# A change to a kernel

A Trainium2 kernel in Tile. Each change is traced through the code before it is run; then its result is given, and at the end why.

## The inputs

From the reference program:

~~~python
D_MODEL = 1024
BATCH = 1
SEQ = 1024
DEPTH = 1
N_BRANCHES = 4
BRANCH_WIDTH = 512
RMS_EPS = 1e-6
S5_GROUP = 16
S5_GROUPS = BRANCH_WIDTH // S5_GROUP
S5_STATE = 64
S5_DT_MIN = 1e-3
S5_DT_MAX = 1e-1
POOL_WINDOWS = (2, 4, 8, 16)
POOL_GROUP = BRANCH_WIDTH // len(POOL_WINDOWS)
SCONV_WIDTH = 3
MLSTM_HEADS = 4
MLSTM_HEAD_DIM = BRANCH_WIDTH // MLSTM_HEADS
MLSTM_CONV_WIDTH = 4
MLSTM_CHUNK = 64
MLSTM_F_BIAS_LO = 3.0
MLSTM_F_BIAS_HI = 6.0
IN_SIZES = (BRANCH_WIDTH, BRANCH_WIDTH,
            BRANCH_WIDTH, BRANCH_WIDTH,
            BRANCH_WIDTH, BRANCH_WIDTH, BRANCH_WIDTH, BRANCH_WIDTH,
            2 * BRANCH_WIDTH, BRANCH_WIDTH, BRANCH_WIDTH, MLSTM_HEADS, MLSTM_HEADS, BRANCH_WIDTH,
            N_BRANCHES * D_MODEL)
N_IN = sum(IN_SIZES)
kernel_name = 'hybrid_s5_pool_sconv_mlstm_gated_parallel'
_first_inputs = setup_inputs
_narrow_inputs = setup_inputs
~~~

The reference program's inputs, by name, type and shape:

~~~text
x: float32 [1, 1024, 1024]
norm_pre_w: float32 [1, 1024]
norm_post_w: float32 [1, 1024]
w_in: float32 [1, 1024, 10760]
s5_A_re: float32 [1, 32, 64]
s5_A_im: float32 [1, 32, 64]
s5_log_dt: float32 [1, 32]
s5_B_re: float32 [1, 32, 64, 16]
s5_B_im: float32 [1, 32, 64, 16]
s5_C_re: float32 [1, 32, 16, 64]
s5_C_im: float32 [1, 32, 16, 64]
s5_D: float32 [1, 512]
s5_w_glu: float32 [1, 512, 512]
pool_w: float32 [1, 4, 128, 128]
pool_scale: float32 [1, 512]
sconv_w: float32 [1, 3, 512]
mlstm_conv_w: float32 [1, 4, 1024]
mlstm_b_i: float32 [1, 4]
mlstm_b_f: float32 [1, 4]
mlstm_norm_w: float32 [1, 512]
w_branch: float32 [1, 4, 512, 1024]
w_out: float32 [1, 1024, 1024]
~~~

## The kernel

This version passes the check below. Parts that the changes do not touch are left out, as marked.

~~~python
import math
from contextlib import ExitStack
import concourse.bass as bass
import concourse.tile as tile
from concourse import mybir
from concourse._compat import with_exitstack
from concourse.masks import make_identity
F32 = mybir.dt.float32
F32R = mybir.dt.float32r
I32 = mybir.dt.int32
AF = mybir.ActivationFunctionType
ALU = mybir.AluOpType
PSUM = bass.MemoryType.PSUM
DRAM = bass.MemoryType.DRAM
P = 128
T = 1024
D = 1024
W = 512
HALF = 512
EPS = 1e-6
C_S5U, C_S5Z, C_PU, C_PZ = 0, 512, 1024, 1536
C_SX, C_SB, C_SC, C_SZ = 2048, 2560, 3072, 3584
C_QK, C_V, C_O, C_IF, C_MZ, C_G = 4096, 5120, 5632, 6144, 6152, 6664
AHEAD = 100
WARM = 24
J = 2
O_LOADS = {2: (0, 1), 3: (2, 3), 4: (4, 5), 5: (6,), 6: (7,)}
S5_TICKS = 6
ROT_TICKS = 4
GATES = tuple((b, d) for b in (3, 0, 1, 2) for d in (0, 2, 4, 6))
EARLY = ((0,), (1,), (2, 3), (4, 5))
ORDER = (3, 0, 1, 2)
PACE = 2
DMA_SCRATCH = 1024
CFG = {"wr": 5, "w": 8, "ws": 3, "u": 3, "g": 12, "m": 4, "mm": 5, "sd": 3, "g2": 17}
MAGIC = 12582912.0
# ... lines 37 to 39 left out
TWO_PI = 2.0 * math.pi
# ... lines 41 to 43 left out
ATANH = [1.0 / (2 * k + 1) for k in range(9)]
class Kern:
    def __init__(self, ctx, tc, io):
        self.ctx, self.tc, self.nc, self.io = ctx, tc, tc.nc, io
        self.n = 0
    def nm(self, s):
        self.n += 1
        return f"{s}_{self.n}"
    def setup(self):
        tc, nc, ctx = self.tc, self.nc, self.ctx
        pool = lambda name, bufs=1, **kw: ctx.enter_context(tc.tile_pool(name=name, bufs=bufs, **kw))
        self.const = pool("const")
        self.bp = pool("blk", 14)
        self.wp = Tags(pool("wp"), CFG)
        self.gp = Tags(pool("gp"), CFG)
# ... lines 59 to 61 left out
        self.g2 = None
        self.latest = {}
        self.sides = []
        self.ident = self.const.tile([P, P], F32, name="ident")
        make_identity(nc, self.ident)
        self.tri = self.const.tile([P, P], F32, name="tri")
        nc.gpsimd.memset(self.tri, 1.0)
        nc.gpsimd.affine_select(out=self.tri, in_=self.tri, pattern=[[1, P]], compare_op=ALU.is_ge,
                                fill=0.0, base=0, channel_multiplier=-1)
        warm = self.const.tile([P, 1], F32, name="warm")
        nc.vector.memset(warm, 1.0)
        nc.scalar.activation(out=warm, in_=warm, func=AF.Sqrt)
        d = lambda name, shape: self.dr.tile(shape, F32, name=name)
        self.vscr, self.oscr = d("vscr", [T, W]), d("oscr", [T, W])
# ... lines 76 to 82 left out
    def blk(self, shape, dt, name):
        return self.bp.tile(shape, dt, tag="blk", name=self.nm(name))
    def slot(self, name, shape=(P, HALF), dt=F32, two=False):
        if two:
            return self.g2.tile(list(shape), dt, tag="g2", name=self.nm(name))
        return self.gp.tile(list(shape), dt, tag="g", name=self.nm(name))
    def stage(self, name, shape=(P, HALF), dt=F32):
        return self.gp.tile(list(shape), dt, tag="m", name=self.nm(name))
    def u(self, name, shape=(P, HALF)):
        return self.wp.tile(list(shape), F32, tag="u", name=self.nm(name))
    def bank(self, name, shape=(P, HALF)):
        return self.mmp.tile(list(shape), F32, tag="mm", name=self.nm(name))
    def side(self, shape, name):
        return self.sdp.tile(shape, F32, tag="sd", name=self.nm(name))
    def tick(self, n=1):
        for _ in range(n):
            self.sides = [g for g in self.sides if next(g, self) is not self]
    def behind(self):
        c = ExitStack()
        for ins in self.latest.values():
            c.enter_context(self.tc.issue_after(ins.ins))
        return c
    def late(self, chain):
        while True:
            with self.behind():
                if next(chain, self) is self:
                    return
            yield
    def drain(self):
        while self.sides:
            self.tick()
    def ahead(self):
        return self.tc.high_priority(AHEAD)
    def split(self, src, hi, lo, hi_eng="act", lo_eng="pool"):
        nc = self.nc
        if hi_eng == "act":
            nc.scalar.activation(out=hi, in_=src, func=AF.Copy)
        else:
            nc.vector.tensor_copy(out=hi, in_=src)
        eng = nc.gpsimd if lo_eng == "pool" else nc.vector
        eng.tensor_tensor(out=lo, in0=src, in1=hi.bitcast(F32), op=ALU.subtract)
    def wsplit(self, src, kt=4):
        hi = self.wp.tile([P, kt, P], F32R, tag="w", name=self.nm("whi"))
        lo = self.wp.tile([P, kt, P], F32R, tag="w", name=self.nm("wlo"))
        self.split(src, hi, lo)
        return hi, lo
    def wraw(self, src, kt=4):
        raw = self.wp.tile([P, kt, P], F32, tag="wr", name=self.nm("raw"))
        self.nc.sync.dma_start(out=raw, in_=src.rearrange("(k p) c -> p k c", p=P))
        return raw
    def wload(self, src, kt=4):
        return self.wsplit(self.wraw(src, kt), kt)
    def mm3(self, out, w, x, kt=4, more=False):
        n, last = 0, 3 * kt - 1
        for a, b in ((w[0], x[0]), (w[0], x[1]), (w[1], x[0])):
            for k in range(kt):
                ins = self.nc.tensor.matmul(out=out, lhsT=a(k), rhs=b(k), start=(n == 0 and not more), stop=(n == last),
                                            skip_group_check=more)
                n += 1
        return ins
    @staticmethod
    def ks(pair):
        return tuple((lambda k, t=t: t[:, k, :]) for t in pair)
    def strassen(self, c1, c2, dest, func=AF.Copy, left=None, right=None):
        nc = self.nc
        w = self.io["w_in"][0] if left is None else left
        B = right or self.B
        tt = nc.vector.tensor_tensor
        raw = {}
        with self.ahead():
            for k in (1, 2):
                for i, c in ((1, c1), (2, c2)):
                    raw[i, k] = self.wraw(w[(k - 1) * HALF:k * HALF, c:c + P])
        def prod(src, key, name, ps=None):
            with self.ahead():
                wt = self.wsplit(src)
            more = ps is not None
            if not more:
                ps = self.bank(name)
            self.main = self.latest["pe"] = self.mm3(ps, self.ks(wt), self.ks(B[key]), more=more)
            self.tick()
            return ps
        def put(i, hf, ps, other=None, op=ALU.add):
            with self.ahead():
                out, view = dest(i, hf)
                if other is None:
                    self.latest["act"] = nc.scalar.activation(out=out, in_=view(ps), func=func)
                    return
                a, b = (other, ps) if op == ALU.subtract else (ps, other)
                self.latest["dve"] = tt(out=out, in0=view(a), in1=view(b), op=op)
                if func != AF.Copy:
                    nc.scalar.activation(out=out, in_=out, func=func)
        def add(name, a, b):
            with self.ahead():
                t = self.u(name)
                self.latest["dve"] = tt(out=t, in0=a, in1=b, op=ALU.add)
            return t
        def s_tile(name, a, b, op):
            with self.ahead():
                t = self.wp.tile([P, 4, P], F32, tag="ws", name=self.nm(name))
                tt(out=t, in0=a, in1=b, op=op)
            return t
        pa = prod(raw[1, 1], "11", "p1")
        with self.ahead():
            p1 = self.u("p1")
            self.latest["act"] = nc.scalar.activation(out=p1, in_=pa, func=AF.Copy)
        s3 = s_tile("s3", raw[1, 1], raw[2, 1], ALU.subtract)
        pc = prod(s3, "t3", "p7")
        s1 = s_tile("s1", raw[2, 1], raw[2, 2], ALU.add)
        s2 = s_tile("s2", s1, raw[1, 1], ALU.subtract)
        s4 = s_tile("s4", raw[1, 2], s2, ALU.subtract)
        u2 = add("u2", prod(s2, "t2", "p6"), p1)
        u3 = add("u3", pc, u2)
        prod(raw[1, 2], "21", "p2", pa)
        put(0, 0, pa)
        pe = prod(s1, "t1", "p5")
        put(1, 1, pe, u3)
        put(1, 0, prod(raw[2, 2], "t4", "p4"), u3, ALU.subtract)
        prod(s4, "22", "p3", pe)
        put(0, 1, pe, u2)
    def rstd(self, pool, ssq, n, inv, tag):
        nc = self.nc
        v = pool.tile([P, n], F32, tag=tag + "v", name=self.nm("rv"))
        r = pool.tile([P, n], F32, tag=tag + "r", name=self.nm("rr"))
        t = pool.tile([P, n], F32, tag=tag + "t", name=self.nm("rt"))
        nc.vector.tensor_scalar(out=v, in0=ssq, scalar1=inv, scalar2=EPS, op0=ALU.mult, op1=ALU.add)
        nc.scalar.activation(out=t, in_=v, func=AF.Sqrt)
        nc.vector.reciprocal(out=r, in_=t)
        if n == 1:
            nc.vector.scalar_tensor_tensor(out=t, in0=r, scalar=v, in1=r, op0=ALU.mult, op1=ALU.mult)
        else:
            nc.vector.tensor_tensor(out=t, in0=r, in1=r, op=ALU.mult)
            nc.vector.tensor_tensor(out=t, in0=t, in1=v, op=ALU.mult)
        nc.vector.tensor_scalar(out=t, in0=t, scalar1=-0.5, scalar2=1.5, op0=ALU.mult, op1=ALU.add)
        nc.vector.tensor_tensor(out=r, in0=r, in1=t, op=ALU.mult)
        return r
    def phase0(self):
        nc, io = self.nc, self.io
        x, wpre = io["x"], io["norm_pre_w"]
        names = ("11", "12", "21", "22")
        self.B = {n: (self.blk([P, 4, HALF], F32R, "bh" + n), self.blk([P, 4, HALF], F32R, "bl" + n)) for n in names}
        self.wv, self.wo = [], []
        wb = self.blk([P, D], F32, "wpre")
        self.warm_up()
        xs = {}
        def load(t, parts):
            xs[t] = self.blk([P, 2, D], F32, "x")
            n = D // parts
            for i in range(parts):
                nc.sync.dma_start(out=xs[t][:, 0, i * n:(i + 1) * n], in_=x[0, t * P:(t + 1) * P, i * n:(i + 1) * n])
        E = mybir.EngineType
        with self.tc.manual_schedule(engines={E.SP, E.Activation, E.DVE, E.Pool}):
            load(0, 2)
            nc.sync.dma_start(out=wb, in_=wpre.partition_broadcast(P))
            raw = [self.wp.tile([P, HALF], F32, tag="wr" if k < 4 else "ws", name=self.nm("raw")) if k < 7 else self.u("raw")
                   for k in range(8)]
            hl = []
            for k in range(8):
                alloc = (lambda n: self.slot(n, dt=F32R, two=True)) if k < 6 else (lambda n: self.stage(n, dt=F32R))
                hl.append((alloc("o2h"), alloc("o2l")))
            self.wv = hl
            def fetch(k):
                nc.sync.dma_start(out=raw[k], in_=io["w_in"][0, k * P:(k + 1) * P, C_V:C_V + HALF])
            def hi(k):
                nc.scalar.activation(out=hl[k][0], in_=raw[k], func=AF.Copy)
            def lo(k, eng):
                eng.tensor_tensor(out=hl[k][1], in0=raw[k], in1=hl[k][0].bitcast(F32), op=ALU.subtract)
            ve, po = nc.vector, nc.gpsimd
            for k in range(4):
                fetch(k)
            load(1, 1)
            for k in range(4, 8):
                fetch(k)
            self.norm(0, xs[0], wb)
            for k in range(3):
                hi(k)
            lo(0, po)
            lo(1, ve)
            self.turn(0, xs[0])
            hi(3)
            lo(2, po)
            lo(3, ve)
            self.norm(1, xs[1], wb)
            for k in range(4, 8):
                hi(k)
                lo(k, po if k % 2 == 0 else ve)
            self.turn(1, xs[1])
        for t in range(2, 8):
            load(t, 1)
            self.norm(t, xs[t], wb)
            self.turn(t, xs[t])
    def warm_up(self):
        nc = self.nc
        z = self.u("z")
        nc.vector.memset(z, 0.0)
        ps = self.bank("warm")
        for _ in range(WARM):
            nc.tensor.matmul(out=ps, lhsT=z[:, 0:P].bitcast(mybir.dt.bfloat16)[:, 0:P], rhs=z.bitcast(mybir.dt.bfloat16)[:, 0:HALF], start=True, stop=True)
    def norm(self, t, xh, wb):
        nc = self.nc
        xt, hn = xh[:, 0, :], xh[:, 1, :]
        ssq = self.const.tile([P, 1], F32, name=self.nm("ssq"))
        if t == 0:
            sq = self.const.tile([P, 2], F32, name="ssq2")
            for i in range(2):
                c = slice(i * HALF, (i + 1) * HALF)
                nc.scalar.activation(out=hn[:, c], in_=xt[:, c], func=AF.Square, accum_out=sq[:, i:i + 1])
            nc.vector.tensor_tensor(out=ssq, in0=sq[:, 0:1], in1=sq[:, 1:2], op=ALU.add)
        else:
            nc.scalar.activation(out=hn, in_=xt, func=AF.Square, accum_out=ssq)
        r = self.rstd(self.const, ssq, 1, 1.0 / D, f"p0{t % 2}")
        for i in range(2):
            c = slice(i * HALF, (i + 1) * HALF)
            nc.vector.scalar_tensor_tensor(out=hn[:, c], in0=xt[:, c], scalar=r, in1=wb[:, c], op0=ALU.mult, op1=ALU.mult)
    def turn(self, t, xh):
        nc = self.nc
        hn = xh[:, 1, :]
        for kk in range(2):
            ps = self.side([P, 4, P], "tp")
            for k in range(4):
                c = (kk * 4 + k) * P
                nc.tensor.transpose(out=ps[:, k, :], in_=hn[:, c:c + P], identity=self.ident)
            bh, bl = self.B[f"{kk + 1}{t // 4 + 1}"]
            s = slice((t % 4) * P, (t % 4 + 1) * P)
            nc.scalar.activation(out=bh[:, :, s], in_=ps, func=AF.Copy)
            nc.vector.tensor_tensor(out=bl[:, :, s], in0=ps, in1=bh[:, :, s].bitcast(F32), op=ALU.subtract)
    def wload_o2(self, c0, k, alloc):
        nc = self.nc
        raw = self.wp.tile([P, HALF], F32, tag="wr", name=self.nm("raw"))
        nc.sync.dma_start(out=raw, in_=self.io["w_in"][0, k * P:(k + 1) * P, c0:c0 + HALF])
        hi, lo = alloc("o2h"), alloc("o2l")
        self.split(raw, hi, lo)
        return hi, lo
    def proj_o2(self, ws, t):
        ps = self.bank("o2")
        s = slice((t % 4) * P, (t % 4 + 1) * P)
        hh, hl = ((lambda k, i=i: self.B[f"{k // 4 + 1}{t // 4 + 1}"][i][:, k % 4, s]) for i in range(2))
        n = 0
        for k0 in (0, 4):
            for a, wi in ((hh, 0), (hl, 0), (hh, 1)):
                for k in range(k0, k0 + 4):
                    self.latest["pe"] = self.nc.tensor.matmul(out=ps, lhsT=a(k), rhs=ws[k][wi], start=(n == 0), stop=(n == 23))
                    n += 1
        return ps
    def combos(self):
        nc = self.nc
        B = self.B
        for key in ("t2", "t3", "t1"):
            B[key] = (self.blk([P, 4, HALF], F32R, "bh" + key), self.blk([P, 4, HALF], F32R, "bl" + key))
        t2s = []
        f = lambda key, i, k: B[key][i][:, k, :].bitcast(F32)
        sub = lambda eng, o, a, b, op=ALU.subtract: eng.tensor_tensor(out=o, in0=a, in1=b, op=op)
        full = {}
        for k in range(4):
            ve, pe = nc.vector, nc.gpsimd
            t1 = self.slot("t1f", two=True)
            tmp = self.slot("tmpf", two=True)
            sub(ve, t1, f("12", 0, k), f("11", 0, k))
            sub(pe, tmp, f("12", 1, k), f("11", 1, k))
            sub(ve, t1, t1, tmp, ALU.add)
            t2 = self.slot("t2f", two=True)
            sub(ve, t2, f("22", 0, k), t1)
            sub(ve, t2, t2, f("22", 1, k), ALU.add)
            t3 = self.slot("t3f", two=True)
            tmp = self.slot("tmpf", two=True)
            sub(pe, t3, f("22", 0, k), f("12", 0, k))
            sub(pe, tmp, f("22", 1, k), f("12", 1, k))
            sub(ve, t3, t3, tmp, ALU.add)
            for key, t in (("t2", t2), ("t3", t3), ("t1", t1)):
                self.split(t, B[key][0][:, k, :], B[key][1][:, k, :], lo_eng="dve" if key == "t2" else "pool")
            full[k] = t2
        return full
    def combos_last(self, full):
        nc, B = self.nc, self.B
        del B["12"]
        B["t4"] = (self.blk([P, 4, HALF], F32R, "bht4"), self.blk([P, 4, HALF], F32R, "blt4"))
        f = lambda key, i, k: B[key][i][:, k, :].bitcast(F32)
        for k in range(4):
            t = full[k]
            nc.vector.tensor_tensor(out=t, in0=t, in1=f("21", 0, k), op=ALU.subtract)
            nc.vector.tensor_tensor(out=t, in0=t, in1=f("21", 1, k), op=ALU.subtract)
            self.split(t, B["t4"][0][:, k, :], B["t4"][1][:, k, :], lo_eng="dve")
    def load_vectors(self):
        nc, io = self.nc, self.io
        rows = self.const.tile([52, P], F32, name="vrows")
        nc.sync.dma_start(out=rows[0:32, :], in_=io["mlstm_conv_w"][0].rearrange("k (t c) -> (k t) c", c=P))
        nc.sync.dma_start(out=rows[32:44, :], in_=io["sconv_w"][0].rearrange("k (t c) -> (k t) c", c=P))
        nc.sync.dma_start(out=rows[44:48, :], in_=io["pool_scale"][0].rearrange("(t c) -> t c", c=P))
        nc.sync.dma_start(out=rows[48:52, :], in_=io["mlstm_norm_w"][0].rearrange("(t c) -> t c", c=P))
        ps = self.side([P, 512], "vps")
        nc.tensor.transpose(out=ps[:, 0:52], in_=rows, identity=self.ident[0:52, 0:52])
        self.vec = self.const.tile([P, 52], F32, name="vec")
        nc.vector.tensor_copy(out=self.vec, in_=ps[:, 0:52])
    def if_weights(self):
        nc = self.nc
        raw = self.u("ifraw", (P, 8, 8))
        nc.sync.dma_start(out=raw, in_=self.io["w_in"][0, :, C_IF:C_IF + 8].rearrange("(k p) c -> p k c", p=P))
        self.wif = self.const.tile([P, 8 * 16 + 112], F32R, name="wif")
        nc.gpsimd.memset(self.wif.bitcast(F32), 0.0)
        w = self.wif[:, 0:P].rearrange("p (k c) -> p k c", c=16)
        nc.vector.tensor_copy(out=w[:, :, 0:8], in_=raw)
        nc.vector.tensor_tensor(out=w[:, :, 8:16], in0=raw, in1=w[:, :, 0:8].bitcast(F32), op=ALU.subtract)
    def if_proj(self):
        nc = self.nc
        self.ifsb = []
        for hf in range(2):
            ps = self.bank("ifp")
            n = 0
            for i in range(2):
                for k in range(8):
                    nc.tensor.matmul(out=ps, lhsT=self.wif[:, k * 16:k * 16 + P], rhs=self.B[f"{k // 4 + 1}{hf + 1}"][i][:, k % 4, :],
                                     start=(n == 0), stop=(n == 15))
                    n += 1
# ... lines 396 to 398 left out
    def mlstm_gates(self):
        nc, io = self.nc, self.io
        ct = lambda shape, name: self.const.tile(shape, F32, name=name)
        tp = self.side([P, 8, 16], "iftp")
        for c in range(8):
            nc.tensor.transpose(out=tp[:, c, :], in_=self.ifsb[c // 4][:, (c % 4) * P:(c % 4 + 1) * P], identity=self.ident[0:16, 0:16])
        ifs = self.u("ifs", (P, 8, 16))
        nc.vector.tensor_copy(out=ifs, in_=tp)
        bias = ct([P, 8], "ifb")
        nc.sync.dma_start(out=bias[:, 0:4], in_=io["mlstm_b_i"].partition_broadcast(P))
        nc.sync.dma_start(out=bias[:, 4:8], in_=io["mlstm_b_f"].partition_broadcast(P))
        gt = ct([P, 8, 8], "gt")
        nc.vector.tensor_tensor(out=gt, in0=ifs[:, :, 0:8], in1=ifs[:, :, 8:16], op=ALU.add)
# ... lines 412 to 426 left out
        for _ in range(4):
            yield
        bps = self.side([P, 8, 4], "bps")
        nc.tensor.matmul(out=bps.rearrange("p c h -> p (c h)"), lhsT=self.tri,
                         rhs=lf.rearrange("p c h -> p (c h)"), start=True, stop=True)
        bt, self.ap = ct([P, 8, 4], "bt"), ct([P, 8, 4], "apt")
# ... lines 433 to 437 left out
        for src, name in ((self.ap, "ar"), (bt, "br")):
            for hf in range(2):
                row = self.slot(name, (4, HALF))
                ps = self.side([4, 4, P], name + "p")
                for c in range(4):
                    nc.tensor.transpose(out=ps[:, c, :], in_=src[:, hf * 4 + c, :], identity=self.ident)
                nc.scalar.activation(out=row, in_=ps.rearrange("p c t -> p (c t)"), func=AF.Copy)
                rows[name, hf] = row
        yield
        sm = self.const.tile([4, 16], F32, name="sm")
        nc.vector.memset(sm, 0.0)
        self.mrow, self.srow = (self.dr.tile([4, T], F32, name=n) for n in ("mrow", "srow"))
        smscr = self.dr.tile([4, 16], F32, name="smscr")
        last = lambda t, a, b: cv(t)[:, a:b, P - 1:P]
        prev = None
        for hf in range(2):
# ... lines 454 to 457 left out
            M = self.slot("Mrow", (4, HALF))
# ... lines 459 to 474 left out
        for _ in range(3):
            yield
        mps = self.side([P, 8, 4], "mps")
        for c in range(8):
            nc.tensor.transpose(out=mps[:, c, :], in_=rows["M", c // 4][:, (c % 4) * P:(c % 4 + 1) * P], identity=self.ident[0:4, 0:4])
        self.enm = ct([P, 8, 4], "enm")
        nc.vector.tensor_tensor(out=self.enm, in0=mps, in1=bt, op=ALU.add)
        nc.scalar.activation(out=self.enm, in_=self.enm, func=AF.Exp, scale=-1.0)
        nc.sync.dma_start(out=smscr, in_=sm)
        smb = ct([P, 4, 16], "smb")
        nc.sync.dma_start(out=smb, in_=smscr.partition_broadcast(P))
        self.dec = ct([P, 4, 8], "dec")
        nc.vector.tensor_tensor(out=self.dec, in0=smb[:, :, 0:8], in1=smb[:, :, 8:16], op=ALU.subtract)
# ... lines 488 to 491 left out
        E = {}
        for n in range(11):
            yield
            if n < 8:
                E[n] = self.slot("E", (P, 4, P))
                nc.sync.dma_start(out=E[n].rearrange("p c t -> p (c t)"),
                                  in_=self.mrow[n // 2:n // 2 + 1, n % 2 * HALF:(n % 2 + 1) * HALF].partition_broadcast(P))
            if 0 <= n - 1 < 8:
                nc.gpsimd.affine_select(out=E[n - 1], in_=E[n - 1], pattern=[[0, 4], [1, P]], compare_op=ALU.is_ge,
# ... lines 501 to 508 left out
    def qk_pair(self, h):
        xc = {}
        def dest(i, hf):
            xc[i, hf] = self.slot("xc", (P, HALF + 3), two=True)
            return xc[i, hf][:, 3:HALF + 3], lambda t: t
        self.strassen(C_QK + h * P, C_QK + W + h * P, dest)
        return xc
    def mlstm_head(self, h, xc):
# ... lines 517 to 522 left out
        ssq = self.const.tile([P, 8], F32, tag="mssq", bufs=2, name=self.nm("mssq"))
        den = self.const.tile([P, 8], F32, tag="den", bufs=2, name=self.nm("den"))
        def first(i, hf):
            x = xc[i, hf]
            if hf:
                nc.vector.tensor_copy(out=x[:, 0:3], in_=xc[i, 0][:, HALF:HALF + 3])
            else:
                nc.gpsimd.memset(x[:, 0:3], 0.0)
            acc[i, hf] = self.slot("cacc", two=True)
            nc.scalar.activation(out=acc[i, hf], in_=x[:, 0:HALF], func=AF.Copy, scale=w(i, 0))
        def taps(i, hf, ks):
            for k in ks:
                nc.vector.scalar_tensor_tensor(out=acc[i, hf], in0=xc[i, hf][:, k:k + HALF], scalar=w(i, k), in1=acc[i, hf],
                                               op0=ALU.mult, op1=ALU.add)
        def sig(i, hf):
            nc.scalar.activation(out=xc[i, hf][:, 0:HALF], in_=acc[i, hf], func=AF.Sigmoid)
        def silu(i, hf):
            nc.gpsimd.tensor_tensor(out=acc[i, hf], in0=acc[i, hf], in1=xc[i, hf][:, 0:HALF], op=ALU.mult)
        def load(hf):
            d = st[hf]
            d["hs_"], d["cs"] = slice(hf * HALF, (hf + 1) * HALF), slice(hf * 4, hf * 4 + 4)
            d["E"] = self.slot("E", (P, 4, P))
            nc.sync.dma_start(out=d["E"].rearrange("p c t -> p (c t)"), in_=self.escr[h][:, d["hs_"]])
            d["v1"] = self.slot("v", (P, 4, P + 1), two=True)
            nc.sync.dma_start(out=d["v1"][:, :, 0:P], in_=self.vscr[d["hs_"], cols].rearrange("(c p) e -> p c e", p=P))
            nc.gpsimd.memset(d["v1"][:, :, P:P + 1], 1.0)
            d["qs"] = self.slot("qs")
            nc.sync.dma_start(out=d["qs"], in_=self.srow[h:h + 1, d["hs_"]].partition_broadcast(P))
        def scores(hf):
            d = st[hf]
            d["kp"] = self.side([P, 4, P], "kp")
            d["sp"] = self.side([P, 4, P], "sp")
            q, k = acc[0, hf], acc[1, hf]
            for c in range(4):
                s = slice(c * P, (c + 1) * P)
                nc.tensor.transpose(out=d["kp"][:, c, :], in_=k[:, s], identity=self.ident)
            for c in range(4):
                s = slice(c * P, (c + 1) * P)
                nc.tensor.matmul(out=d["sp"][:, c, :], lhsT=k[:, s], rhs=q[:, s], start=True, stop=True)
        def weigh(hf):
            d = st[hf]
            d["kw"] = self.slot("kw", (P, 4, P))
            nc.vector.tensor_tensor(out=d["kw"], in0=d["kp"], in1=self.ws[:, d["cs"], h:h + 1].to_broadcast([P, 4, P]), op=ALU.mult)
            nc.vector.scalar_tensor_tensor(out=d["E"], in0=d["sp"], scalar=sc, in1=d["E"], op0=ALU.mult, op1=ALU.mult)
            nc.gpsimd.tensor_tensor(out=d["qs"], in0=acc[0, hf], in1=d["qs"], op=ALU.mult)
        def updates(hf):
            d = st[hf]
            d["cp"] = []
            for c2 in range(2):
                cp = self.side([P, 2, 256], "cp")
                for cc in range(1 if hf and c2 else 2):
                    cl = c2 * 2 + cc
                    nc.tensor.matmul(out=cp[:, cc, 0:P + 1], lhsT=d["kw"][:, cl, :], rhs=d["v1"][:, cl, :], start=True, stop=True)
                    d["cp"].append(cp[:, cc, 0:P + 1])
        def states(hf):
            d = st[hf]
            d["C"] = self.slot("Cs", (P, 4, P + 1))
            for cl, cp in enumerate(d["cp"]):
                c = hf * 4 + cl
                o = d["C"][:, cl, :]
                if c == 0:
                    nc.vector.tensor_copy(out=o, in_=cp)
                else:
                    nc.vector.scalar_tensor_tensor(out=o, in0=st["C", c], scalar=self.dec[:, h, c:c + 1], in1=cp,
                                                   op0=ALU.mult, op1=ALU.add)
                st["C", c + 1] = o
        def load_o(hf):
            d = st[hf]
            d["hs"] = self.slot("hs", (P, 4, P), two=True)
            d["o"] = self.slot("o", (P, 4, P), two=True)
            nc.sync.dma_start(out=d["o"], in_=self.oscr[d["hs_"], cols].rearrange("(c p) e -> p c e", p=P))
        def outputs(hf, c2):
            d = st[hf]
            npz = d["np", c2] = self.side([P, 2, 256], "np")
            for cc in range(2):
                cl = c2 * 2 + cc
                c = hf * 4 + cl
                ov = npz[:, cc, 0:P + 1]
                nc.tensor.matmul(out=ov, lhsT=d["E"][:, cl, :], rhs=d["v1"][:, cl, :], start=True, stop=(c == 0))
                if c > 0:
                    nc.tensor.matmul(out=ov, lhsT=d["qs"][:, cl * P:(cl + 1) * P], rhs=st["C", c], start=False, stop=True)
        def divide(hf, c2):
            d = st[hf]
# ... lines 606 to 616 left out
        def squares(hf):
            d = st[hf]
            for cl in range(4):
                n = hf * 4 + cl
                nc.scalar.activation(out=d["o"][:, cl, :], in_=d["hs"][:, cl, :], func=AF.Square, accum_out=ssq[:, n:n + 1])
        def scale(hf):
            hs = st[hf]["hs"]
            nc.gpsimd.tensor_tensor(out=hs, in0=hs, in1=st["r"][:, hf * 4:hf * 4 + 4].unsqueeze(2).to_broadcast([P, 4, P]), op=ALU.mult)
        def store(hf):
            d = st[hf]
            tp = self.side([P, 4, P], "htp")
            for c in range(4):
                nc.tensor.transpose(out=tp[:, c, :], in_=d["hs"][:, c, :], identity=self.ident)
            y = self.stage("yd")
            nc.scalar.activation(out=y, in_=tp.rearrange("p c t -> p (c t)"), func=AF.Copy, scale=self.vec[:, 48 + h:49 + h])
            nc.sync.dma_start(out=self.yscr[3][cols, d["hs_"]], in_=y)
# ... lines 633 to 694 left out
        yield
        st["r"] = self.rstd(self.const, ssq, 8, 1.0 / P, "ml")
        scale(0)
        yield
# ... lines 699 to 706 left out
        def dest(j, hf):
            t[j, hf] = self.slot("sx" if j == 0 else "sc", (P, HALF + 2) if j == 0 else (P, HALF))
            return (t[j, hf][:, 2:HALF + 2] if j == 0 else t[j, hf]), lambda a: a
# ... lines 710 to 725 left out
        def dest(j, hf):
            t[j, hf] = self.slot("sb")
            return t[j, hf], lambda a: a
# ... lines 729 to 736 left out
    def pool_uz(self, i):
        nc = self.nc
        t = {}
        def dest(j, hf):
            t[j, hf] = self.slot("pu", (P, HALF + 16)) if j == 0 else self.slot("pz")
            return (t[j, hf][:, 16:HALF + 16] if j == 0 else t[j, hf]), lambda a: a
        self.strassen(C_PU + i * P, C_PZ + i * P, dest)
        self.sides.append(self.pool_chain(i, t))
    def pool_chain(self, i, t):
# ... lines 746 to 749 left out
        nc.vector.tensor_copy(out=t[0, 1][:, 0:16], in_=t[0, 0][:, HALF:HALF + 16])
        with self.ahead():
            w = self.wload(io["pool_w"][0, i], 1)
        for hf in range(2):
# ... lines 754 to 761 left out
            if hf == 0:
                hd = self.const.tile([P, 16], F32, tag="phd", name=self.nm("phd"))
# ... lines 764 to 768 left out
            ph, pl = self.slot("ph", dt=F32R), self.slot("pl", dt=F32R)
            self.split(s, ph, pl, lo_eng="dve")
            sg = self.stage("psg")
            nc.scalar.activation(out=sg, in_=z, func=AF.Sigmoid)
# ... lines 773 to 782 left out
    def s5_u(self, i):
        t = {}
        def dest(j, hf):
            t[j, hf] = self.slot("s5u")
            v = lambda a: a.rearrange("p (c t) -> p c t", t=8)
            return t[j, hf].rearrange("p (t c) -> p c t", t=8), v
        self.strassen(C_S5U + i * P, C_S5U + (i + 1) * P, dest)
        for (j, hf), u in t.items():
            self.nc.sync.dma_start(out=self.us5[hf, (i + j) * P:(i + j + 1) * P, :], in_=u)
# ... lines 792 to 819 left out
    def cmul(self, eng, orr, oi, ar, ai, br, bi, t):
        tt = eng.tensor_tensor
        tt(out=orr, in0=ar, in1=br, op=ALU.mult)
        tt(out=t, in0=ai, in1=bi, op=ALU.mult)
        tt(out=orr, in0=orr, in1=t, op=ALU.subtract)
        tt(out=oi, in0=ar, in1=bi, op=ALU.mult)
        tt(out=t, in0=ai, in1=br, op=ALU.mult)
        tt(out=oi, in0=oi, in1=t, op=ALU.add)
    def s5_params(self):
# ... lines 829 to 833 left out
        def cols(n, shape=None):
            i = 0 if used[0] + n <= HALF else 1
            t = pool[i][:, used[i]:used[i] + n]
            used[i] += n
            return t
# ... lines 839 to 855 left out
        for i in range(3):
            nc.tensor.transpose(out=pps[:, i, :], in_=prow[:, i, :], identity=self.ident[0:16, 0:16])
        par = cols(48).rearrange("p (i j) -> p i j", i=3)
        nc.vector.tensor_copy(out=par, in_=pps)
        are, aim, ldt2 = par[:, 0, :], par[:, 1, :], par[:, 2, :]
        dt, _ = yield from self.s5_exp(tl, ldt2, "e1", False)
# ... lines 862 to 965 left out
    def s5_gen(self, sp):
        nc, io = self.nc, self.io
        ts, tt, stt = nc.vector.tensor_scalar, nc.vector.tensor_tensor, nc.vector.scalar_tensor_tensor
        tl = lambda name, shape=(P, 16), dt=F32: sp.tile(list(shape), dt, name="s5" + name)
        lr, li, r8, pwr, pwi = (self.s5[n] for n in ("lr", "li", "r8", "pwr", "pwi"))
        Br, Bi = (sp.tile([P, 16, 16], F32, tag="m2", name="s5" + n) for n in ("Br", "Bi"))
# ... lines 972 to 974 left out
        for nm_, dst in (("s5_C_re", Cr), ("s5_C_im", Ci)):
            cin = sp.tile([P, 4, 2, 64], F32, tag="m2", name=self.nm("cin"))
# ... lines 977 to 980 left out
            for i in range(4):
                nc.tensor.transpose(out=cps[:, i, :, :].rearrange("p g c -> p (g c)"),
                                    in_=cin[:, i, :, :].rearrange("p d n -> p (d n)"), identity=self.ident)
            for gp in range(2):
# ... lines 985 to 992 left out
        for gp in range(2):
            nc.tensor.transpose(out=dps[:, gp, :], in_=drow[:, gp, :, :].rearrange("b j p -> b (j p)"), identity=self.ident[0:8, 0:8])
        dcol = tl("dcol", (64, 2, 8))
        nc.vector.tensor_copy(out=dcol, in_=dps)
# ... lines 997 to 1009 left out
        bt = sp.tile([P, 16, 16], F32, tag="s2", name="s5bt")
# ... lines 1011 to 1024 left out
        s1 = lambda name: sp.tile([P, J, P], F32, tag="s1", name=self.nm(name))
        s2 = lambda name: sp.tile([P, 2, J, P], F32, tag="s2", name=self.nm(name))
        def inputs(b):
            V = sp.tile([P, 2 * J, P], F32, tag="m2", name=self.nm("V"))
            for hf in range(2):
                nc.sync.dma_start(out=V[:, :, hf * 64:hf * 64 + 64], in_=usv[hf][:, b * 2 * J:(b + 1) * 2 * J, :])
            return V
        def rotations(b):
            t = sp.tile([P, 2, J, P], F32, tag="cs", name=self.nm("rot"))
            nc.sync.dma_start(out=t.rearrange("p r j c -> p (r j c)"), in_=self.s5rot[b])
            return t
        def in_map(b):
            j = slice(b * J, b * J + J)
            wr, wi, wt = s1("wr"), s1("wi"), s1("wt")
            v4 = lambda t: t.rearrange("q j (p t) -> q j p t", t=8)
            pw = lambda t: t[:, j, 1:9].unsqueeze(2).to_broadcast([P, J, 16, 8])
            bb = lambda t: t[:, j, :].unsqueeze(3).to_broadcast([P, J, 16, 8])
            self.cmul(nc.vector, v4(wr), v4(wi), pw(rvr), pw(rvi), bb(bbr), bb(bbi), v4(wt))
            return wr, wi
        def out_map(b):
            j = slice(b * J, b * J + J)
            car = sp.tile([P, J, 9, 16], F32, tag="car", name=self.nm("car"))
            cai = sp.tile([P, J, 9, 16], F32, tag="cai", name=self.nm("cai"))
            cat = sp.tile([P, J, 9, 16], F32, tag="s2", name=self.nm("cat"))
# ... lines 1049 to 1059 left out
        for b in range(16 // J):
            j = slice(b * J, b * J + J)
            yield
            wps = self.side([P, J, 2, P], "wps")
            with self.tc.issue_after(self.main.ins):
                for jj in range(J):
                    nc.tensor.transpose(out=wps[:, jj, 0, :], in_=wr[:, jj, :], identity=self.ident)
                    nc.tensor.transpose(out=wps[:, jj, 1, :], in_=wi[:, jj, :], identity=self.ident)
            Wb = sp.tile([P, J, 2, P], F32, tag="m2", name=self.nm("Wb"))
            nc.scalar.activation(out=Wb, in_=wps, func=AF.Copy)
            yield
            kps = [self.side([64, P], "kps") for _ in range(2)]
            Tt = sp.tile([P, 2 * J, P], F32, tag="m2", name=self.nm("T"))
            for n, (bb_, ca) in enumerate(((bbr17, car), (bbi17, cai))):
                for jj in range(J):
                    for gp in range(2):
                        q = slice(gp * 64, gp * 64 + 64)
                        nc.tensor.matmul(out=kps[gp][32 * jj:32 * jj + 32, :],
                                         lhsT=bb_[q, b * J + jj:b * J + jj + 2, :].rearrange("q j p -> q (j p)"),
                                         rhs=ca[q, jj, 1:9, :].rearrange("q d p -> q (d p)"), start=(n == 0), stop=(n == 1))
            for gp in range(2):
# ... lines 1081 to 1083 left out
                for jj in range(J):
                    kv = ks[32 * jj:32 * jj + 16, 0:P]
                    nc.sync.dma_start(out=Tt[:, 2 * jj + gp, :],
                                      in_=bass.AP(tensor=kv.tensor, offset=kv.offset, ap=[kv.ap[0], [16, 8], kv.ap[1]]))
            rt = s2("rt")
            for ri in range(2):
# ... lines 1090 to 1092 left out
            for jj in range(J):
                for gp in range(2):
                    q = slice(gp * 64, gp * 64 + 64)
                    for ri in range(2):
                        nc.tensor.matmul(out=xps[q, ri, jj, :], lhsT=Wb[:, jj, ri, q], rhs=V[:, 2 * jj + gp, :],
                                         start=True, stop=True)
            cs, sn2, t0 = rot[:, 0], rot[:, 1], s1("t0")
            U, Z = s2("U"), s2("Z")
# ... lines 1101 to 1108 left out
            X = U
# ... lines 1110 to 1126 left out
            for n, (gp, jj, w, x) in enumerate(steps):
                with self.tc.issue_after((prev or self.main).ins):
                    prev = nc.tensor.matmul(out=yps[gp][:, jj, :], lhsT=w, rhs=x, start=(n < 2), stop=(n >= len(steps) - 2),
                                            skip_group_check=True)
            Y = sp.tile([P, 2 * J, P], F32, tag="m2", name=self.nm("Y"))
# ... lines 1132 to 1139 left out
    def s5_glu(self):
# ... lines 1141 to 1148 left out
        for hf in range(2):
            s = slice(hf * HALF, (hf + 1) * HALF)
            ys = []
            for i in range(4):
                yh, yl = self.slot("yah", dt=F32R, two=True), self.slot("yal", dt=F32R, two=True)
                self.split(g[hf, i], yh, yl, hi_eng="dve", lo_eng="dve")
                ys.append((g[hf, i], yh, yl))
            yield
            yield
            for m in range(4):
                with self.ahead():
                    w = self.wload(io["s5_w_glu"][0, :, m * P:(m + 1) * P])
                gl = self.side([P, HALF], "glu")
# ... lines 1162 to 1166 left out
                zt, st = z.rearrange("p (c t) -> p t c", t=8), sg.rearrange("p (t c) -> p t c", t=8)
                back = bass.AP(tensor=st.tensor, offset=st.offset + 7 * 64, ap=[st.ap[0], [-64, 8], [1, 64]])
                nc.vector.tensor_tensor(out=zt, in0=back, in1=zt, op=ALU.mult)
                sg = z
# ... lines 1171 to 1173 left out
    def put_yz(self, yz, key, src, two):
        hi, lo = self.slot("yzh", dt=F32R, two=two), self.slot("yzl", dt=F32R, two=two)
        self.split(src, hi, lo, lo_eng="dve")
        yz[key] = (hi, lo)
    def load_y(self, bi, i, hf, y=None):
        y = self.stage("y") if y is None else y
        self.ld = self.nc.sync.dma_start(out=y, in_=self.yscr[bi][i * P:(i + 1) * P, hf * HALF:(hf + 1) * HALF])
        return y
    def load_yz(self, bi, yz, halves=(0, 1), two=True):
        for hf in halves:
            for i in range(4):
                self.put_yz(yz, (i, hf), self.load_y(bi, i, hf), two)
                if i % 2:
                    yield
    def load_last(self):
        self.last_yz = {}
        for _ in self.load_yz(ORDER[-1], self.last_yz, (0,), False):
            pass
        self.ready.add(ORDER[-1])
# ... lines 1193 to 1195 left out
        def dest(j, hf):
            t[j, hf] = self.slot("z")
            return t[j, hf], lambda a: a
# ... lines 1199 to 1207 left out
    def gates(self, bi, d):
        t = {}
        def dest(j, hf):
            t[j, hf] = self.slot("sg")
            return t[j, hf], lambda a: a
        c = C_G + bi * D + d * P
        self.strassen(c, c + P, dest, AF.Sigmoid)
        return t
    def part(self, scr, i, hf):
        return scr[i * P:(i + 1) * P, hf * HALF:(hf + 1) * HALF]
    def keep_gates(self, bi, d):
        for (j, hf), sg in self.gates(bi, d).items():
            self.nc.sync.dma_start(out=self.part(self.gscr[bi], d + j, hf), in_=sg)
    def merge(self, w, yz, bi, d, hf):
        nc = self.nc
        sg = self.slot("sg")
        nc.sync.dma_start(out=sg, in_=self.part(self.gscr[bi], d, hf))
        bps = self.bank("br")
        self.mm3(bps, self.ks(w), (lambda k: yz[k, hf][0], lambda k: yz[k, hf][1]))
        place = self.part(self.mscr, d, hf)
# ... lines 1228 to 1234 left out
        if bi == ORDER[-1]:
            if d % 4 == 0:
                self.M[d // 4, hf] = self.blk([P, 4, HALF], F32, "merged")
            nc.gpsimd.tensor_tensor(out=self.M[d // 4, hf][:, d % 4, :], in0=sg, in1=m, op=ALU.add)
            return
        nc.gpsimd.tensor_tensor(out=sg, in0=sg, in1=m, op=ALU.add)
        self.late = (place, sg)
    def store_sum(self):
        if self.late:
            self.nc.sync.dma_start(out=self.late[0], in_=self.late[1])
        self.late = None
    def branch_w(self, bi, d):
        with self.ahead():
            return self.wload(self.io["w_branch"][0, bi, :, d * P:(d + 1) * P])
    def merges(self):
# ... lines 1250 to 1258 left out
                rest = self.load_yz(bi, yz, (1,))
            else:
                yz = {}
                yield from self.load_yz(bi, yz)
                if bi == ORDER[0]:
                    yield
                    yield
            for n in range(16):
                d, hf = (n % 8, n // 8) if last else (n // 2, n % 2)
                if last or hf == 0:
                    w = self.branch_w(bi, d)
                self.merge(w, yz, bi, d, hf)
                if last:
                    next(rest, None)
                for _ in range(PACE):
                    yield
                if last and n % 8 == 7:
                    self.halves += 1
    def out_operands(self):
        nc, w = self.nc, self.io["w_out"]
        self.C = {}
        for kk in range(2):
            for nh in range(2):
                hi, lo = self.C[kk, nh] = tuple(self.blk([P, 4, HALF], F32R, n) for n in ("woh", "wol"))
                for k in range(4):
                    t = self.wp.tile([P, HALF], F32, tag="ws", name=self.nm("wo"))
                    r = kk * HALF + k * P
                    with self.tc.issue_after(self.ld.ins):
                        nc.sync.dma_start(out=t, in_=w[0, r:r + P, nh * HALF:(nh + 1) * HALF])
                    self.split(t, hi[:, k, :], lo[:, k, :], lo_eng="dve" if k % 2 else "pool")
                    yield
    def final_vectors(self):
        nc, io = self.nc, self.io
        self.pw = []
        for nh in range(2):
            t = self.slot("pw", two=True)
            with self.tc.issue_after(self.ld.ins):
                nc.sync.dma_start(out=t, in_=io["norm_post_w"][:, nh * HALF:(nh + 1) * HALF].partition_broadcast(P))
            self.pw.append(t)
    def final(self, t):
        nc, io = self.nc, self.io
        s = slice((t % 4) * P, (t % 4 + 1) * P)
        rows = slice(t * P, (t + 1) * P)
        with self.ahead():
            left = [self.wsplit(self.M[kk, t // 4][:, :, s]) for kk in range(2)]
        x, c = [], []
        for nh in range(2):
            x.append(self.slot("x", two=True))
            with self.tc.issue_after(self.ld.ins):
                nc.sync.dma_start(out=x[nh], in_=io["x"][0, rows, nh * HALF:(nh + 1) * HALF])
        ssq = self.const.tile([P, 2], F32, tag="fssq", bufs=2, name=self.nm("fssq"))
        for nh in range(2):
            ps = self.bank("out")
            for kk in range(2):
                hi, lo = self.C[kk, nh]
                self.mm3(ps, self.ks(left[kk]), (lambda k: hi[:, k, :], lambda k: lo[:, k, :]), more=kk > 0)
            with self.ahead():
                jk = self.stage("jk")
                nc.scalar.activation(out=jk, in_=ps, func=AF.Square, accum_out=ssq[:, nh:nh + 1])
                c.append(self.slot("c"))
                nc.vector.tensor_tensor(out=c[nh], in0=ps, in1=self.pw[nh], op=ALU.mult)
            self.tick()
        with self.ahead():
            nc.vector.tensor_tensor(out=ssq[:, 0:1], in0=ssq[:, 0:1], in1=ssq[:, 1:2], op=ALU.add)
            r = self.rstd(self.const, ssq[:, 0:1], 1, 1.0 / D, f"p0{t % 2}")
        for nh in range(2):
            nc.vector.scalar_tensor_tensor(out=c[nh], in0=c[nh], scalar=r, in1=x[nh], op0=ALU.mult, op1=ALU.add)
            nc.sync.dma_start(out=io["out"][0, rows, nh * HALF:(nh + 1) * HALF], in_=c[nh])
    def run(self):
        nc, tc = self.nc, self.tc
        self.setup()
        with tc.tile_pool(name="g2a", bufs=CFG["g2"] - 1) as self.g2:
            self.phase0()
            self.load_vectors()
            rc = self.const.tile([P, 16], F32, name="rcnt")
            rci = self.const.tile([P, 16], I32, name="rcnti")
            nc.gpsimd.iota(rci, pattern=[[1, 16]], base=1, channel_multiplier=0)
            nc.vector.tensor_copy(out=rc, in_=rci)
            nc.vector.reciprocal(out=rc, in_=rc)
            self.rcnt = rc
            self.if_weights()
            def alloc(n):
                if len(self.wo) < 4:
                    return self.wp.tile([P, HALF], F32R, tag="w", name=self.nm(n))
                return self.slot(n, dt=F32R)
            for t in range(8):
                ps = self.proj_o2(self.wv, t)
                st = self.u("vst")
                self.latest["act"] = nc.scalar.activation(out=st, in_=ps, func=AF.Copy)
                nc.sync.dma_start(out=self.vscr[t * P:(t + 1) * P, :], in_=st)
                with self.behind():
                    for k in O_LOADS.get(t, ()):
                        self.wo.append(self.wload_o2(C_O, k, alloc))
            self.if_proj()
            full = self.combos()
            for t in range(8):
                ps = self.proj_o2(self.wo, t)
                st = self.u("ost")
                self.latest["act"] = nc.scalar.activation(out=st, in_=ps, func=AF.Sigmoid)
                nc.sync.dma_start(out=self.oscr[t * P:(t + 1) * P, :], in_=st)
                if t == 1:
                    self.sides.append(self.late(self.mlstm_gates()))
                    self.params = self.late(self.s5_params())
                    self.sides.append(self.params)
                self.tick()
                if t > 2:
                    next(self.params)
                    next(self.params)
            self.combos_last(full)
            between = (lambda: self.s5_u(0), lambda: self.s5_u(2), lambda: None, lambda: None)
            for h in range(4):
                xc = self.qk_pair(h)
                self.sides.append(self.late(self.mlstm_head(h, xc)))
                between[h]()
                for n in EARLY[h]:
                    self.keep_gates(*GATES[n])
            self.drain()
        with tc.tile_pool(name="sp", bufs=1) as sp0:
            s5 = self.s5_gen(Tags(sp0, S5_BUFS))
            self.sides.append(s5)
            for n in range(EARLY[-1][-1] + 1, len(GATES) - 2):
                self.keep_gates(*GATES[n])
            for i in (0, 2):
                self.gate_path(0, C_S5Z, i)
            while any(g is s5 for g in self.sides):
                self.tick()
        with tc.tile_pool(name="g2b", bufs=CFG["g2"]) as self.g2:
            self.sides.append(self.s5_glu())
            for i in (0, 2):
                self.keep_gates(*GATES[len(GATES) - 2 + i // 2])
                self.gate_path(3, C_MZ, i)
            self.drain()
            self.ready |= {0, 3}
            merges = self.merges()
            self.sides.append(merges)
            for i in range(4):
                self.pool_uz(i)
            for i in range(4):
                self.sconv_bz(i, self.sconv_xc(i))
            self.load_last()
            prep = self.out_operands()
            while self.halves == 0:
                self.tick()
                next(prep, None)
            for _ in prep:
                pass
            self.final_vectors()
            for t in range(8):
                if t == 4:
                    self.drain()
                self.final(t)
class Tags:
    def __init__(self, pool, bufs):
        self.pool, self.bufs = pool, bufs
    def tile(self, shape, dt, name, tag=None):
        if tag is None:
            return self.pool.tile(shape, dt, name=name)
        return self.pool.tile(shape, dt, tag=tag, bufs=self.bufs[tag], name=name)
S5_BUFS = {"s1": 4, "s2": 3, "car": 1, "cai": 1, "cs": 2, "m2": 4}
@with_exitstack
def kernel_body(ctx: ExitStack, tc: tile.TileContext, **io):
    Kern(ctx, tc, io).run()
_INS = ['x', 'norm_pre_w', 'norm_post_w', 'w_in', 's5_A_re', 's5_A_im', 's5_log_dt', 's5_B_re', 's5_B_im',
        's5_C_re', 's5_C_im', 's5_D', 's5_w_glu', 'pool_w', 'pool_scale', 'sconv_w', 'mlstm_conv_w',
        'mlstm_b_i', 'mlstm_b_f', 'mlstm_norm_w', 'w_branch', 'w_out']
def build(nc, shapes):
    import numpy as _np
    io = {}
    for name in _INS:
        shape, dtype = shapes[name]
        io[name] = nc.dram_tensor(f"in_{name}_dram", shape, mybir.dt.from_np(_np.dtype(dtype)), kind="ExternalInput").ap()
    io["out"] = nc.dram_tensor("out_0_dram", (1, T, D), F32, kind="ExternalOutput").ap()
    with tile.TileContext(nc, schedule_with_timeline_sim=True) as tc:
        kernel_body(tc, **io)
def kernel(**inputs):
    import numpy as _np
    import concourse.bacc as _bacc
    from concourse.bass_utils import run_bass_kernel_spmd as _run
    nc = _bacc.Bacc("TRN2", target_bir_lowering=False, num_devices=1, dynamic_dma_scratch_size=DMA_SCRATCH)
    arrays = {f"in_{n}_dram": _np.ascontiguousarray(inputs[n]) for n in _INS}
    build(nc, {n: (inputs[n].shape, inputs[n].dtype) for n in _INS})
    r = _run(nc, [arrays], core_ids=[0])
    return r.results[0]["out_0_dram"]
~~~

## The check

Each version is built for the chip and then run in the instruction-level simulator with its race detector on. The run must end, and the outputs must be finite and agree with the reference within bounds. A version can fail by a data race, a semaphore race, a deadlock, NaN or inf, wrong values, a read of memory that it has not written, or a refusal by the build. The simulator fills memory that was never written with NaN and refuses most reads of bytes that still belong to an earlier tile. Tile gives a tile its slot at its first write; tiles of one tag take their slots in the order in which the code first writes them, while other ready work may be reordered; a deadlock over slots is found when the kernel is built. The race detector takes semaphore waits and drains, with what follows from them, as order. Queue order serves between TensorE's matmuls and transposes, except in the row-tile case below; on another engine it does not order a compute instruction's write after an earlier compute instruction's read, whatever the distance. It also counts as data races, when nothing orders them, two engines on one PSUM bank and 32-partition quadrant, reads included; two matmuls from different row tiles of one tiling mode into one bank and quadrant; and two Pool instructions in which different Q7 cores both read or both write the same 16 partitions, the cores being counted from each operand's start partition. A wait on an engine's compute instruction covers its earlier compute instructions. Most reads of SBUF or PSUM bytes last written under another tensor's name are refused, padding included.

## Change 1, to the kernel above

~~~diff
--- before.py
+++ after.py
@@ -222,8 +222,10 @@
         names = ("11", "12", "21", "22")
         self.B = {n: (self.blk([P, 4, HALF], F32R, "bh" + n), self.blk([P, 4, HALF], F32R, "bl" + n)) for n in names}
         self.wv, self.wo = [], []
-        wb = self.blk([P, D], F32, "wpre")
-        self.warm_up()
+        ones = self.tri[0:1, :]
+        wrow = self.blk([1, D], F32, "wrow")
+        wb = [self.bank("wpre") for _ in range(2)]
+        z, warm = self.warm_up(WARM // 2)
         xs = {}
         def load(t, parts):
             xs[t] = self.blk([P, 2, D], F32, "x")
@@ -232,8 +234,11 @@
                 nc.sync.dma_start(out=xs[t][:, 0, i * n:(i + 1) * n], in_=x[0, t * P:(t + 1) * P, i * n:(i + 1) * n])
         E = mybir.EngineType
         with self.tc.manual_schedule(engines={E.SP, E.Activation, E.DVE, E.Pool}):
+            nc.sync.dma_start(out=wrow, in_=wpre)
             load(0, 2)
-            nc.sync.dma_start(out=wb, in_=wpre.partition_broadcast(P))
+            for i in range(2):
+                nc.tensor.matmul(out=wb[i], lhsT=ones, rhs=wrow[:, i * HALF:(i + 1) * HALF], start=True, stop=True)
+            self.warm_up(WARM - WARM // 2, z, warm)
             raw = [self.wp.tile([P, HALF], F32, tag="wr" if k < 4 else "ws", name=self.nm("raw")) if k < 7 else self.u("raw")
                    for k in range(8)]
             hl = []
@@ -271,13 +276,15 @@
             load(t, 1)
             self.norm(t, xs[t], wb)
             self.turn(t, xs[t])
-    def warm_up(self):
-        nc = self.nc
-        z = self.u("z")
-        nc.vector.memset(z, 0.0)
-        ps = self.bank("warm")
-        for _ in range(WARM):
+    def warm_up(self, n, z=None, ps=None):
+        nc = self.nc
+        if z is None:
+            z = self.u("z")
+            nc.vector.memset(z, 0.0)
+            ps = self.bank("warm")
+        for _ in range(n):
             nc.tensor.matmul(out=ps, lhsT=z[:, 0:P].bitcast(mybir.dt.bfloat16)[:, 0:P], rhs=z.bitcast(mybir.dt.bfloat16)[:, 0:HALF], start=True, stop=True)
+        return z, ps
     def norm(self, t, xh, wb):
         nc = self.nc
         xt, hn = xh[:, 0, :], xh[:, 1, :]
@@ -293,7 +300,7 @@
         r = self.rstd(self.const, ssq, 1, 1.0 / D, f"p0{t % 2}")
         for i in range(2):
             c = slice(i * HALF, (i + 1) * HALF)
-            nc.vector.scalar_tensor_tensor(out=hn[:, c], in0=xt[:, c], scalar=r, in1=wb[:, c], op0=ALU.mult, op1=ALU.mult)
+            self.latest["dve"] = nc.vector.scalar_tensor_tensor(out=hn[:, c], in0=xt[:, c], scalar=r, in1=wb[i], op0=ALU.mult, op1=ALU.mult)
     def turn(self, t, xh):
         nc = self.nc
         hn = xh[:, 1, :]
@@ -1336,7 +1343,8 @@
             nc.vector.tensor_copy(out=rc, in_=rci)
             nc.vector.reciprocal(out=rc, in_=rc)
             self.rcnt = rc
-            self.if_weights()
+            with self.behind():
+                self.if_weights()
             def alloc(n):
                 if len(self.wo) < 4:
                     return self.wp.tile([P, HALF], F32R, tag="w", name=self.nm(n))
~~~

### Trace

1. Hunks in order.
 - phase0 setup: `wb` [P, D] in tag "blk" becomes `wrow` [1, D] in "blk". Two PSUM tiles `wpre` in tag "mm" and `ones = self.tri[0:1, :]` are added, and `warm_up` now issues 12 matmuls and returns `z, warm`.
 - Manual block: the `wrow` DMA goes first on SP and the broadcast DMA goes away. Two K=1 matmuls fill `wb[0]` and `wb[1]`, then 12 more warm matmuls follow.
 - `warm_up`: takes a count and optionally an existing `z` and bank.
 - `norm`: `in1` is `wb[i]` in PSUM, and the instruction is stored in `self.latest["dve"]`.
 - `run`: `if_weights` is traced under `self.behind()`.

2. Who writes the new stationary operand? `make_identity` is followed by `nc.gpsimd.memset(self.tri, 1.0)` and then `affine_select` with pattern `[[1, P]]`, base 0, multiplier -1, `is_ge`. Element (p, j) stays 1 where j - p >= 0. In row 0 that holds for j = 0, 64 and 127, so all 128 columns are 1.0. Row 31, for comparison, would have zeros, but only `[0:1]` is taken. `tri` is a const tile that no printed line rewrites. The Pool write to PE read is a tracked tile dependency.

3. Shape of the row. `io["norm_post_w"][:, nh * HALF:...]` treats the sister vector as 2-D, and with DEPTH = 1 a `norm_pre_w` of (1, 1024) fits `wrow` [1, 1024]. The DMA writes all 4096 bytes of partition 0. The matmuls read `wrow[:, 0:512]` and `wrow[:, 512:1024]`, partition 0 only. Does any read reach partitions 1 to 127 of that slot? Neither matmul names them, and nothing else reads `wrow`.

4. Matmul legality and values. `lhsT` is [1, 128], `rhs` is [1, 512], `out` is [128, 512], all fp32. The contraction is one partition starting at 0, and 512 fp32 values fill exactly one 2 KiB bank, the limit that the Trainium skill gives on its PSUM page. Output (p, c) = 1.0 * w[c]; for i = 1, w[512 + c]. With `start=True` each group resets its bits and overwrites, so old bank contents do not enter. The result matches the old broadcast, column for column: `c = slice(i * HALF, ...)` in `xt` pairs with `wb[i]`.

5. The new PSUM operand on VectorE. `scalar_tensor_tensor(out=hn[:, c], in0=xt[:, c], scalar=r, in1=wb[i])`: `xt` is SBUF, `r` is an SBUF [P, 1], `wb[i]` is PSUM, out is SBUF. Is there more than one PSUM tensor input? There is one, which the PSUM page allows; all operands start at partition 0. Both are [P, 512].

6. PSUM slots. "mm" has 5 slots and "sd" 3, eight banks in all. First writes in code order are warm, wpre 0, wpre 1, so three mm slots are taken. `turn` uses only `side`. No other `bank` call occurs until `proj_o2` after phase0. There o2 tiles 0 and 1 take the two free slots, the third can take warm's, and the fourth and fifth take whichever slot is released first, an earlier o2 tile's or one of `wpre`, whose last reader is norm(7). Does norm(7) depend on any o2 result? It needs x[7], `r` and `wb`, none of which comes from a projection. No cycle forms.

7. Bank conflicts. During norm, DVE reads the `wpre` banks. PE then writes the warm bank (second batch) and the sd banks (transposes), which are other banks. The reader of `wb[i]` waits for its matmul. The o2 matmul that later takes a `wpre` bank follows the release, hence the DVE reads. Row tiles: within the `wpre` banks' first lives there is one K=1 write each, and the next writer comes behind that release. The K=128 warm writes go to their own bank. Nothing shares a bank and quadrant unordered.

8. Warm-up second half. `self.warm_up(WARM - WARM // 2, z, warm)`: 24 - 12 = 12 matmuls with the same `z` and `ps`; `z is None` is false, so there is no second memset. Matmul 0 and matmul 11 write the full bank with start and stop set, on one queue. `z` was wholly zeroed, so its bf16 view is finite. Is the `u` tag squeezed by the longer life of `z`? Its order is z, raw[7], ifraw, then vst; three slots hold the first three. vst 0 takes the first of these slots to be released, and `z` ends with the second warm batch, which reads only `z`. That closes without a loop.

9. "blk", 14 slots. Eight B tiles plus wrow plus x tiles. First writes run: wrow, x0, x1, then B "11" and "21" in turn(0), and "12" and "22" at t = 4. `wrow` now ends at the second K=1 matmul, earlier than `wb` ended before, so pressure only falls. combos needs 8 + 6 = 14 tiles; x tiles and wrow are all released by then. The slot size stays 8 KiB.

10. The manual block fixes the order on SP, ACT, DVE and Pool; PE is not listed. Can DVE's norm(0) block something PE needs? The K=1 matmuls need `tri` (Pool, before the block), `wrow` (first SP DMA) and free banks. The first warm batch needs the `z` memset, traced on DVE before the block. PE's chain contains nothing behind norm(0) in DVE order until the transposes of turn(0), which follow norm(0) anyway. Norm(1) repeats the same pattern against data already in `wb`.

11. `self.latest["dve"]` and `behind`. After phase0 the dictionary holds only "dve", the i = 1 instruction of norm(7). `issue_after` adds a NoSync edge to DVE instructions in `if_weights`: the `tensor_copy` and the `tensor_tensor`. Could norm(7) wait on them? They write `wif`, which outside `if_weights` is first read in `if_proj`, and they read only `wif` itself and the `ifraw` tile that the DMA fills in a free u slot. No path leads back to norm(7). Later `behind()` blocks add the same backward edge until strassen replaces the entry. Every such edge points at an earlier traced instruction. The edge carries no sync, yet no data order rests on it: `raw` to `w` and `w` to the subtraction remain tracked. The call's return value is used through `.ins`, as `tt`'s is in strassen.

12. Left-out lines: setup is partly hidden (where `mmp` and `sdp` are made), as is if_proj's tail. The printed CFG and the `bank`/`side` helpers give the tags; the verdict rests on those.

13. Weighing. No certain fault was found, and no possible race either. The riskiest new access is DVE reading `wb[i]` in PSUM through all eight norms while PE is busy; it is closed by `wb = [self.bank("wpre") for _ in range(2)]`, which gives it banks that no other tile shares until its release. A remaining small risk is a builder rule about the fp32 K=1 matmul or PE work inside the manual block. The expected outcome is a pass.

Verdict before the run: it passes the check (chance of passing: 89 in 100).

### Result

The version passed the check. It also gave the right result on a Trainium2 chip.

## Why change 1 passed

A near version was refused by the build:

~~~text
ValueError: Not enough space for pool "sp" with 34.5 kb per partition, max_allocated=0 in MemoryType.SB. There was 34 kb per partition left
  Pool allocated at kernel.py:1384
  line 1447, in kernel: build(nc, {n: (inputs[n].shape, inputs[n].dtype) for n in _INS})
  line 1440, in build: kernel_body(tc, **io)
~~~

From that version to this one:

~~~diff
--- before.py
+++ after.py
@@ -223,6 +223,5 @@
         self.B = {n: (self.blk([P, 4, HALF], F32R, "bh" + n), self.blk([P, 4, HALF], F32R, "bl" + n)) for n in names}
         self.wv, self.wo = [], []
-        ones = self.const.tile([1, P], F32, name="ones")
-        nc.vector.memset(ones, 1.0)
+        ones = self.tri[0:1, :]
         wrow = self.blk([1, D], F32, "wrow")
         wb = [self.bank("wpre") for _ in range(2)]
@@ -302,5 +301,5 @@
         for i in range(2):
             c = slice(i * HALF, (i + 1) * HALF)
-            nc.vector.scalar_tensor_tensor(out=hn[:, c], in0=xt[:, c], scalar=r, in1=wb[i], op0=ALU.mult, op1=ALU.mult)
+            self.latest["dve"] = nc.vector.scalar_tensor_tensor(out=hn[:, c], in0=xt[:, c], scalar=r, in1=wb[i], op0=ALU.mult, op1=ALU.mult)
     def turn(self, t, xh):
         nc = self.nc
@@ -1345,5 +1344,6 @@
             nc.vector.reciprocal(out=rc, in_=rc)
             self.rcnt = rc
-            self.if_weights()
+            with self.behind():
+                self.if_weights()
             def alloc(n):
                 if len(self.wo) < 4:
~~~

The easiest place to break is SBUF space. The K=1 broadcast matmuls need a row of 128 ones. In the near version it was a new `const` tile, `self.const.tile([1, P], F32, name="ones")`. One partition of data still reserves its bytes on every partition: 128 × 4 = 512 bytes, 0.5 KiB. The `const` pool stays open for the whole kernel, so pool "sp" (34.5 kb) found only 34 kb: short by 0.5 kb, exactly that tile's size. The message prints the two figures; it does not name the tile.

Here `ones = self.tri[0:1, :]` reuses bytes already paid for. The values are right because `affine_select` with `pattern=[[1, P]]`, base 0 and multiplier -1 keeps 1.0 wherever j - p >= 0, which in row 0 is all 128 columns.

`wrow` takes a "blk" slot in place of `wb`, and the broadcast weights sit in two "mm" banks, so neither adds SBUF. The other differing lines, `self.latest["dve"] = ...` and `with self.behind():`, allocate nothing; they bear on order only.

The refusal rule comes from the message; the reservation on all partitions comes from the allocator's description. VectorE may read one PSUM tensor, by the Trainium skill's PSUM page, and `in1=wb[i]` is the only one.

The trace in hindsight. The forecast was right. Step 2 decided the values: row 0 of `tri` is all ones. Steps 4 to 7 close the bank, operand and slot risks, with three of five "mm" slots taken and the two `wpre` ones held through the norms. The trace did not meet the tightest risk, though: step 9 shows that the "blk" slots suffice, but no step asks what the `const` pool costs or why the ones row is a slice of `tri`, where 0.5 KiB decides whether "sp" fits. The result settles step 13's doubts about the fp32 K=1 matmul and PE work inside the manual block; the chip run agrees. Step 12 names the left-out parts of `setup` and `if_proj`; the pass supports the slot counts taken from the printed CFG.

To carry over. When a change needs a small constant operand, count a new tile in a pool open for the whole kernel at its full free size on every partition, even with one row, and check it against the tightest later pool; if an existing tile is sliced instead, check that exactly the slice read holds the needed values.
